# A change to a kernel

A Trainium2 kernel in raw Bass. Each change is traced through the code before it is run; then its result is given, and at the end why.

## The inputs

From the reference program:

~~~python
D_MODEL = 1024
BATCH = 1
SEQ = 512
DEPTH = 1
DEC_BATCH = 8
DEC_SEQ = 16
PAST_LEN = 256
CHUNK = 64
N_META = 16
META_CHUNK = -1
Q_BLOCK = 128
D_CONV = D_MODEL
CONV_W = 3
N_HEADS = 8
D_QK = 64
D_V = 2 * D_QK
D_ATTN = N_HEADS * D_V
PROJ_SIZES = (D_CONV, D_CONV, D_CONV, N_HEADS * 2 * D_QK, N_HEADS * 2 * D_QK, D_ATTN, D_MODEL, D_MODEL)
PROJ_SPLITS = (D_CONV, 2 * D_CONV, 3 * D_CONV, 3 * D_CONV + N_HEADS * 2 * D_QK, 3 * D_CONV + N_HEADS * 4 * D_QK, 3 * D_CONV + N_HEADS * 4 * D_QK + D_ATTN, 3 * D_CONV + N_HEADS * 4 * D_QK + D_ATTN + D_MODEL)
D_PROJ = 3 * D_CONV + N_HEADS * 4 * D_QK + D_ATTN + 2 * D_MODEL
N_GROUPS = 4
EXP_PER_GROUP = 8
N_EXPERTS = N_GROUPS * EXP_PER_GROUP
TOP_K_INNER = 2
D_EXPERT = D_MODEL // 4
ALPHA = (2.0 * DEPTH) ** 0.25
BETA = (8.0 * DEPTH) ** -0.25
LN_EPS = 1e-5
RMS_EPS = 1e-5
kernel_name = 'hybrid_conv_diffattn_hmoe_stream_step'
_drawn_inputs = setup_inputs
def setup_inputs(seed: int = 0) -> dict:
    key = jax.random.key(seed)
    ks = jax.random.split(key, 24)
    nrm = jax.random.normal
    f32 = jnp.float32
    return {
        'x_prompt': nrm(ks[0], (BATCH, SEQ, D_MODEL), f32),
        'x_sample': nrm(ks[1], (DEC_BATCH, DEC_SEQ, D_MODEL), f32),
        'cache_k': nrm(ks[2], (DEPTH, DEC_BATCH, N_META + PAST_LEN, N_HEADS, 2 * D_QK), f32),
        'cache_v': nrm(ks[3], (DEPTH, DEC_BATCH, N_META + PAST_LEN, N_HEADS, D_V), f32),
        'state_conv': nrm(ks[4], (DEPTH, DEC_BATCH, CONV_W - 1, D_CONV), f32),
        'meta_tokens': nrm(ks[5], (N_META, D_MODEL), f32),
        'w_in': nrm(ks[6], (DEPTH, D_MODEL, D_PROJ), f32) * D_MODEL ** -0.5,
        'conv_w': nrm(ks[7], (DEPTH, CONV_W, D_CONV), f32) * CONV_W ** -0.5,
        'lambda_qk': nrm(ks[8], (DEPTH, 4, D_QK), f32) * 0.1,
        'subln_g': 1.0 + 0.02 * nrm(ks[9], (DEPTH, D_V), f32),
        'w_branch': nrm(ks[10], (DEPTH, 2, D_CONV, D_MODEL), f32) * D_CONV ** -0.5,
        'w_out': nrm(ks[11], (DEPTH, D_MODEL, D_MODEL), f32) * (D_MODEL ** -0.5 * BETA),
        'ln1_g': 1.0 + 0.02 * nrm(ks[12], (DEPTH, D_MODEL), f32),
        'ln1_b': 0.02 * nrm(ks[13], (DEPTH, D_MODEL), f32),
        'w_group': nrm(ks[14], (DEPTH, D_MODEL, N_GROUPS), f32) * D_MODEL ** -0.5,
        'b_group': 0.01 * nrm(ks[15], (DEPTH, N_GROUPS), f32),
        'w_router': nrm(ks[16], (DEPTH, D_MODEL, N_EXPERTS), f32) * D_MODEL ** -0.5,
        'b_router': 0.01 * nrm(ks[17], (DEPTH, N_EXPERTS), f32),
        'w_gate_up': nrm(ks[18], (DEPTH, N_EXPERTS, D_MODEL, 2 * D_EXPERT), f32) * D_MODEL ** -0.5,
        'w_down': nrm(ks[19], (DEPTH, N_EXPERTS, D_EXPERT, D_MODEL), f32) * (D_EXPERT ** -0.5 * BETA),
        'ln2_g': 1.0 + 0.02 * nrm(ks[20], (DEPTH, D_MODEL), f32),
        'ln2_b': 0.02 * nrm(ks[21], (DEPTH, D_MODEL), f32),
    }
def setup_inputs(seed=0):
    import zlib
    import numpy as np
    out = dict(_drawn_inputs(seed))
    spreads = {}
    factors = {'subln_g': 6.148, 'b_group': 174.034, 'b_router': 8.0, 'ln2_g': 25.573, 'ln2_b': 23.831}
    for name, (base, spread) in spreads.items():
        noise = np.random.default_rng([zlib.crc32(name.encode()), seed]).standard_normal(out[name].shape)
        drawn = base * np.exp(spread * noise) if base else spread * noise
        out[name] = jnp.asarray(drawn.astype(out[name].dtype))
    for name, factor in factors.items():
        out[name] = (out[name] * factor).astype(out[name].dtype)
    return out
~~~

## The kernel

This version passes the check below. Parts that the changes do not touch are left out, as marked.

~~~python
from contextlib import ExitStack
import concourse.bass as bass
import numpy as np
from concourse import mybir
F32 = mybir.dt.float32
F32R = mybir.dt.float32r
U32 = mybir.dt.uint32
I32 = mybir.dt.int32
ALU = mybir.AluOpType
ACT = mybir.ActivationFunctionType
AX = mybir.AxisListType
P = 128
D = 1024
KT = D // P
META, SEQ, STREAMS, NEW, PAST = 16, 512, 8, 16, 256
SAMPLE = STREAMS * NEW
T = META + SEQ + SAMPLE
TOK = SEQ + SAMPLE
HALF = T // 2
TB = TOK // P
# ... lines 21 to 24 left out
OWN = 2
# ... lines 26 to 29 left out
MASKED = -1e30
EXPERTS, PER_GROUP, GROUPS = 32, 8, 4
DE = 256
SPARE = (2 * TOK) // (P + 1)
BLOCKS = EXPERTS + SPARE
# ... lines 35 to 37 left out
UNITS = ["h", "cg", "bg", "gc", "ga", "k", "v", "q"]
NU = len(UNITS)
C_ID, C_SPREAD, C_MASK, C_UPPER = 0, 128, 384, 640
C_GROUP, C_EXPERT, C_BLOCK, C_FIRST, C_SIGN, C_TOKEN, C_COLUMN = 768, 800, 832, 848, 880, 881, 892
# ... lines 42 to 61 left out
def wait(eng, sem, value):
    if not isinstance(value, int) or value > 0:
        eng.wait_ge(sem, value)
def slab(nc, ctx, name, floats):
    base = (nc.sbuf_base + 31) // 32 * 32
    ctx.enter_context(nc.sbuf_tensor(name, [P, floats], F32))
    return lambda name, shape, dt, at: nc.alloc_sbuf_tensor_at(name, shape, dt, offset=base + 4 * at)
def project_and_attend(nc, d, keep):
    with ExitStack() as ctx:
        sb = lambda name, shape, dt=F32: ctx.enter_context(nc.sbuf_tensor(name, shape, dt))
        pb = lambda name, shape: ctx.enter_context(nc.psum_tensor(name, shape, F32))
        sem = lambda name: ctx.enter_context(nc.semaphore(name))
        yc, ya, const = keep["yc"], keep["ya"], keep["const"]
# ... lines 75 to 83 left out
        at = (OWN + 1) * (STREAMS * P + P)
# ... lines 85 to 121 left out
        s = {n: sem("a_" + n) for n in names}
        x_in = [sem("a_x_in0"), sem("a_x_in1")]
        w_in_sem = [sem("a_w_in0"), sem("a_w_in1")]
        gate_stored = [sem("a_gate_stored0"), sem("a_gate_stored1")]
        gate_in = [sem("a_gate_in0"), sem("a_gate_in1")]
        evicted = [sem("a_evicted0"), sem("a_evicted1")]
# ... lines 128 to 150 left out
        def columns(u, half):
            first, w = (0, HALF) if UNITS[u] in ("h", "cg", "k", "v") else (META, TOK // 2)
# ... lines 153 to 156 left out
        def _(sp):
            sp.dma_start(const[:], d["const"][:, 0:C_COLUMN]).then_inc(s["const_in"], 16)
            sp.dma_start(meta_rows, d["meta_tokens"]).then_inc(s["meta_in"], 16)
            for b in range(TB):
# ... lines 161 to 163 left out
                if b == 0:
                    sp.dma_start(state_rows, d["state_conv"][0].rearrange("s j d -> (s j) d")).then_inc(s["state_in"], 16)
                    sp.dma_start(lam_in[:], d["lambda_qk"].rearrange("l a b -> l (a b)").to_broadcast((P, 256))).then_inc(s["lam_in_sem"], 16)
# ... lines 167 to 211 left out
        def _(pe):
            pe.wait_ge(s["const_in"], 16)
            for f in range(2 * TB + 2):
                b, half = divmod(f, 2)
                rows, w = (x_rows[b % 2], P) if b < TB else (meta_rows, META)
# ... lines 217 to 380 left out
        def _(act):
            act.wait_ge(s["lam_sums"], 1)
            act.activation(lam[:, 2:4], lam[:, 0:2], ACT.Exp).then_inc(s["lam_exp"], 1)
            for f in range(2 * TB + 2):
                b, half = divmod(f, 2)
                w, at = (P, META + P * b) if b < TB else (META, 0)
                bank = (bank_t, bank_o)[f % 2][:].rearrange("p (k c) -> p k c", k=4)
                act.wait_ge(s["turned"], f + 1)
                act.copy(x_hi[:, 4 * half:4 * half + 4, at:at + w], bank[:, :, 0:w]).then_inc(s["turned_hi"], 1)
# ... lines 390 to 443 left out
            def take_output(i, n, first, w):
                act.wait_ge(s["o_full"], fill_o(i, n) + 1)
                act.copy(ya[:, bass.ds(i - 1, 1), first:first + w].rearrange("p a t -> p (a t)"), bank_o[:, 0:w])
                act.activation(square[:, first:first + w], bank_o[:, 0:w], ACT.Square).then_inc(s["o_free"], 1)
            def take_rows(i, n):
                if n == 0:
                    wait(act, s["kv_stored"], 96 * i)
                rows = (k_rows, v_rows)[n]
                act.wait_ge(s["t_full"], rows_t(i, n) + 1)
                act.copy(rows[:, 0:QB, :], bank_t[:].rearrange("p (t c) -> p t c", c=P)).then_inc(s["t_free"], 1)
                act.wait_ge(s["r_full"], 2 * i + n + 1)
                act.copy(rows[:, 4, :], bank_r[:, 0:P])
                act.copy(rows[0:META, 5, :], bank_r[0:META, P:2 * P]).then_inc(s["r_free"], 1)
                act.wait_ge(s["t_free"], rows_t(i, n) + 1)
                act.wait_ge(s["r_free"], 2 * i + n + 1)
                for which in ("kv"[n],):
                    out = d["new_" + which + "_prompt"][0, 0, :, bass.ds(i, 1), :].rearrange("t a c -> t (a c)")
                    act.dma_start(out[0:META, :], rows[0:META, 5, :]).then_inc(s["kv_stored"], 16)
                    act.dma_start(out[META:META + SEQ, :].rearrange("(b p) c -> p b c", p=P), rows[:, 0:QB, :]).then_inc(s["kv_stored"], 16)
                    out = d["new_" + which + "_sample"][0, :, :, bass.ds(i, 1), :].rearrange("s q a c -> (s q) (a c)")
                    act.dma_start(out, rows[:, 4, :]).then_inc(s["kv_stored"], 16)
# ... lines 465 to 543 left out
        def _(v):
# ... lines 545 to 556 left out
            v.sem_inc(s["lam_sums"], 1)
# ... lines 558 to 564 left out
            for f in range(2 * TB + 2):
                b, half = divmod(f, 2)
                w, at = (P, META + P * b) if b < TB else (META, 0)
                bank = (bank_t, bank_o)[f % 2][:].rearrange("p (k c) -> p k c", k=4)
                v.wait_ge(s["turned_hi"], f + 1)
                v.tensor_tensor(x_lo[:, 4 * half:4 * half + 4, at:at + w], bank[:, :, 0:w],
                                x_hi[:, 4 * half:4 * half + 4, at:at + w].bitcast(F32), ALU.subtract).then_inc(s["turned_lo"], 1)
            v.drain()
            v.sem_inc(s["o_free"], 1)
            v.wait_ge(s["taps_in"], 16 * KT)
            v.wait_ge(s["hist_done"], 1)
            def split(i, u, pair=None):
                n = NU * i + u if pair is None else 2 * pair + u
                v.wait_ge(s["split_hi"], n + 1)
                v.tensor_tensor(w_lo[:, u % 2], w_raw[:, u % 2], w_hi[:, u % 2].bitcast(F32), ALU.subtract).then_inc(s["split_lo"], 1)
            def evict_cg(i):
                n = NU * i + 1
                for half in range(2):
# ... lines 583 to 585 left out
                    v.tensor_tensor(u_buf[:, lo:hi], bank_u[half][:, 0:HALF], h_buf[:, lo:hi], ALU.mult).then_inc(evicted[half], 1)
# ... lines 587 to 603 left out
            def evict_bg(i):
                n = NU * i + 2
                for half in range(2):
                    w = TOK // 2
                    v.wait_ge(s["half_done"], 2 * n + half + 1)
                    v.tensor_tensor(yc[:, bass.ds(i, 1), w * half:w * (half + 1)].rearrange("p a t -> p (a t)"),
                                    bank_u[half][:, 0:w], conv[:, w * half:w * (half + 1)], ALU.mult).then_inc(evicted[half], 1)
# ... lines 611 to 614 left out
            def maximum(i, n, w):
                for m in range(2):
# ... lines 617 to 626 left out
                    v.tensor_scalar(neg_max[:, m:m + 1], neg_max[:, m:m + 1], -SCALE, None, ALU.mult).then_inc(max_ready[m], 1)
            def spread_rows(i):
# ... lines 629 to 635 left out
                v.sem_inc(s["spread_ready"], 1)
# ... lines 637 to 642 left out
            def combine_maps(i, b):
# ... lines 644 to 651 left out
                v.scalar_tensor_tensor(mix[:, b % 2, 0:w], prob[:, 1, 0:w], inv[:, 2:3], mix[:, b % 2, 0:w], ALU.mult, ALU.add).then_inc(s["mix_ready"], 1)
# ... lines 653 to 660 left out
            def split_conv():
                for k in range(KT):
                    v.wait_ge(s["yc_hi_done"], k + 1)
                    v.tensor_tensor(x_lo[:, k, 0:TOK], yc[:, k], x_hi[:, k, 0:TOK].bitcast(F32), ALU.subtract).then_inc(s["yc_lo_done"], 1)
            def split_head(k):
                v.wait_ge(s["ya_hi_done"], k + 1)
                v.tensor_tensor(ya_lo[:, k], ya[:, k], ya_hi[:, k].bitcast(F32), ALU.subtract).then_inc(s["ya_lo_done"], 1)
            def evict_branch(br, m, par):
                n = BRANCH[br] + m
                v.wait_ge(s["gate_ready"], KT * br + m + 1)
                for half in range(2):
                    cols = slice(TOK // 2 * half, TOK // 2 * (half + 1))
                    v.wait_ge(s["half_done"], 2 * n + half + 1)
                    to = one(yc, m, cols) if br == 0 else gated[:, cols]
                    v.tensor_tensor(to, bank_u[half][:, 0:TOK // 2], gate[:, par, cols], ALU.mult).then_inc(evicted[half], 1)
            def lay_out_q(i):
                for half in range(2):
                    v.wait_ge(evicted[half], NU * i + 8)
                for m in range(2):
                    r = slice(64 * m, 64 * m + 64)
# ... lines 681 to 721 left out
            def second_branch(q, par, end):
# ... lines 723 to 729 left out
                v.tensor_tensor(one(yc, m), gated, one(yc, m), ALU.add).then_inc(s["merged_done"], 1)
                v.wait_ge(s["merged_hi"], m + 1)
                v.tensor_tensor(one(x_lo, m), one(yc, m), one(x_hi, m).bitcast(F32), ALU.subtract)
# ... lines 733 to 739 left out
def moments(v, pre, stats, mv, scratch, steps):
# ... lines 741 to 745 left out
    v.tensor_scalar(scratch[:, 2:3], mv[:, 0:1], -1.0, None, ALU.mult).then_inc(steps[0], 1)
def scale_shift(v, out, centered_rows, scratch, gain, shift, n, steps):
    v.wait_ge(steps[1], n)
    v.reciprocal(scratch[:, 1:2], scratch[:, 0:1])
    v.drain()
    v.scalar_tensor_tensor(centered_rows, centered_rows, scratch[:, 1:2], gain, ALU.mult, ALU.mult)
    v.drain()
    return v.tensor_tensor(out, centered_rows, shift, ALU.add)
def route(nc, d, keep):
    with ExitStack() as ctx:
        sb = lambda name, shape, dt=F32: ctx.enter_context(nc.sbuf_tensor(name, shape, dt))
        pb = lambda name: ctx.enter_context(nc.psum_tensor(name, [P, 512], F32))
        sem = lambda name: ctx.enter_context(nc.semaphore("r_" + name))
        m_hi, m_lo, const, h = keep["x_hi"], keep["x_lo"], keep["const"], keep["h"]
        weights, eid = keep["weights"], keep["eid"]
        ident = const[:, C_ID:C_ID + P]
# ... lines 762 to 765 left out
        pre, hT = free[:, 0:2 * D].rearrange("p (b n) -> p b n", n=D), free[:, 2 * D:3 * D].rearrange("p (k c) -> p k c", k=KT)
        ln_g, ln_b = free[:, 3 * D:4 * D], free[:, 4 * D:5 * D]
        w_router, b_router = sb("w_router_sb", [P, KT, 36]), sb("b_router_sb", [P, 36])
        stats, mv, scratch, eps = sb("stats", [P, 12]), sb("mv", [P, 2]), sb("scratch1", [P, 4]), sb("eps1", [P, 1])
        logits = sb("logits", [P, TB, 36])
        group8, top8, idx8 = sb("group8", [P, TB, 8]), sb("top8", [P, TB, 8]), sb("idx8", [P, TB, 8], U32)
        pick_f = sb("pick_f", [P, 4, TB])
        masked, offm = sb("masked", [P, TB, EXPERTS]), sb("offm", [P, TB, EXPERTS])
        first, second, both = (sb(n, [P, TB, EXPERTS]) for n in ("first", "second", "both"))
        shifted, expd = sb("shifted", [P, TB, 8]), sb("expd", [P, TB, 8])
        soft = sb("soft", [P, 6, TB])
        ones, zeros = sb("ones1", [P, P]), sb("zeros1", [P, EXPERTS])
# ... lines 778 to 783 stand in the diff
        over = sb("over", [P, TB, EXPERTS])
        ahead = sb("ahead", [P, TB + 1, EXPERTS])
        choice_f, above = sb("choice_f", [P, BLOCKS]), sb("above", [P, BLOCKS])
        choice, token = keep["choice"], keep["token"]
        slot_f = sb("slot_f", [P, 2, TB])
        bank = [[pb(f"rbank{a}{b}") for b in range(2)] for a in range(2)]
        bank_h = [pb("bank_h0"), pb("bank_h1")]
        bank_l, bank_c = pb("bank_l"), pb("bank_c")
        w_loaded = keep["w_out_in"]
# ... lines 793 to 799 stand in the diff
        def _(sp):
            for k in range(KT):
                if k >= 2:
                    sp.wait_ge(split_lo, k - 1)
                    sp.dma_start(w_raw[:, k % 2], d["w_out"][0, P * k:P * (k + 1), :]).then_inc(w_loaded[k % 2], 16)
                if 2 <= k < 4:
                    sp.dma_start(x_rows[:, k - 2], d["x_prompt"][0, P * (k - 2):P * (k - 1), :]).then_inc(x_loaded[k - 2], 16)
                if k == 3:
                    sp.dma_start(column[:], d["const"][:, C_COLUMN:C_END]).then_inc(small_in, 16)
                    sp.dma_start(ln_g, d["ln1_g"].to_broadcast((P, D))).then_inc(small_in, 16)
                    sp.dma_start(ln_b, d["ln1_b"].to_broadcast((P, D))).then_inc(small_in, 16)
                    sp.dma_start(b_router[:, 0:4], d["b_group"].to_broadcast((P, 4))).then_inc(small_in, 16)
                    sp.dma_start(b_router[:, 4:36], d["b_router"].to_broadcast((P, 32))).then_inc(small_in, 16)
                    sp.dma_start(w_router[:, :, 0:4], d["w_group"][0].rearrange("(k p) n -> p k n", p=P)).then_inc(small_in, 16)
                    sp.dma_start(w_router[:, :, 4:36], d["w_router"][0].rearrange("(k p) n -> p k n", p=P)).then_inc(small_in, 16)
# ... lines 815 to 827 left out
            sp.wait_ge(out_done, TB)
# ... lines 829 to 833 left out
        def _(pe):
            def out_rows(b):
                wait(pe, taken, b - 1)
                for k in range(KT):
                    pe.wait_ge(split_lo, k + 1)
                    rows = slice(P * b, P * (b + 1))
                    for strip in range(2):
                        out, cols = bank[b % 2][strip][:], slice(512 * strip, 512 * (strip + 1))
                        pe.matmul(out, m_hi[:, k, rows], w_hi[:, k, cols], start=(k == 0), stop=False)
                        pe.matmul(out, m_hi[:, k, rows], w_lo[:, k, cols], start=False, stop=False)
                        last = pe.matmul(out, m_lo[:, k, rows], w_hi[:, k, cols], start=False, stop=(k == KT - 1))
                last.then_inc(out_done, 1)
            def router(b):
# ... lines 847 to 849 left out
                    last = pe.transpose(bank_h[k // 4][:, P * (k % 4):P * (k % 4 + 1)], h[:, b, P * k:P * (k + 1)], ident)
                    if k % 4 == 3:
                        last.then_inc(h_turned, 1)
                pe.wait_ge(h_taken, 2 * b + 2)
                if b == 0:
                    pe.wait_ge(small_in, SMALL)
                for k in range(KT):
                    last = pe.matmul(bank_l[:, 64 * b:64 * b + 36], hT[:, k, :], w_router[:, k, :], start=(k == 0), stop=(k == KT - 1))
                last.then_inc(logits_done, 1)
            for b in range(TB + 1):
                if b < TB:
# ... lines 861 to 867 stand in the diff
            last = pe.matmul(bank_c[:, 256:256 + EXPERTS * TB], ones[:], flat, start=True, stop=True)
# ... lines 869 to 874 stand in the diff
        def _(act):
            for k in range(KT):
                act.wait_ge(w_loaded[k % 2], 16 * (k // 2 + 1))
                act.copy(w_hi[:, k], w_raw[:, k % 2]).then_inc(split_hi, 1)
            act.wait_ge(consts_done, 1)
            for b in range(TB):
                center(act, pre[:, b % 2, :], pre[:, b % 2, :], mv, scratch, eps, b + 1, (var_ready, root_done))
                for half in range(2):
                    act.wait_ge(h_turned, 2 * b + half + 1)
                    wait(act, logits_done, b)
                    act.copy(hT[:, 4 * half:4 * half + 4, :], bank_h[half][:].rearrange("p (k c) -> p k c", k=4)).then_inc(h_taken, 1)
            up_raw, down_raw, (up_hi, _), (down_hi, _) = keep["up_raw"][0], keep["down_raw"][0], keep["up_parts"], keep["down_parts"]
            act.wait_ge(out_done, TB)
            act.wait_ge(keep["up_in"][0], 16)
            for x in range(4):
                act.copy(up_hi[:, 2 * x:2 * x + 2, :], up_raw[:, 2 * x:2 * x + 2, :]).then_inc(keep["up_hi_done"], 1)
# ... lines 891 to 900 stand in the diff
                g.wait_ge(keep["up_hi_done"], x + 1)
                g.tensor_tensor(up_lo[:, t, :], keep["up_raw"][0][:, t, :], up_hi[:, t, :].bitcast(F32), ALU.subtract).then_inc(keep["up_lo_done"], 1)
# ... lines 903 to 908 stand in the diff
            v.memset(zeros[:], 0.0)
# ... lines 910 to 915 stand in the diff
            v.wait_ge(small_in, SMALL)
            for b in range(TB):
                v.wait_ge(out_done, b + 1)
                v.wait_ge(x_loaded[b % 2], 16 * (b // 2 + 1))
                p = pre[:, b % 2, :]
                for strip in range(2):
                    cols = slice(512 * strip, 512 * (strip + 1))
                    last = v.scalar_tensor_tensor(p[:, cols], x_rows[:, b % 2, cols], ALPHA, bank[b % 2][strip][:], ALU.mult, ALU.add)
                last.then_inc(taken, 1)
# ... lines 925 to 978 stand in the diff
            v.tensor_copy(ahead[:, 1:TB + 1, :], bank_c[:, 256:256 + EXPERTS * TB].rearrange("p (b e) -> p b e", b=TB))
            v.drain()
            for b in range(1, TB):
# ... lines 982 to 993 stand in the diff
            v.drain()
            v.scalar_tensor_tensor(tmp, starts, float(EXPERTS - 1), const[:, C_EXPERT:C_EXPERT + EXPERTS], ALU.add, ALU.subtract)
            v.tensor_scalar(offm[:], over[:], float(P), float(P), ALU.is_ge, ALU.mult)
            v.drain()
            v.tensor_tensor(offm[:], offm[:], per_expert[:, 2:3, :].to_broadcast((P, TB, EXPERTS)), ALU.mult)
            v.tensor_tensor(over[:], over[:], const[:, C_FIRST:C_FIRST + EXPERTS].rearrange("p (a e) -> p a e", a=1).to_broadcast((P, TB, EXPERTS)), ALU.add)
            v.drain()
            v.tensor_tensor(offm[:], offm[:], over[:], ALU.add)
            v.drain()
            for n, hot in enumerate((first, second)):
                v.tensor_tensor(masked[:], hot[:], offm[:], ALU.mult)
                v.drain()
                v.tensor_reduce(slot_f[:, n, :], masked[:], AX.X, ALU.add)
                v.drain()
            all_slots = slot_f[:].rearrange("p n b -> p (n b)")
            v.tensor_scalar(block_f[:], all_slots, 1.0 / P, -(P - 1) / 2 / P, ALU.mult, ALU.add)
            v.drain()
            for shift in (ROUND, -ROUND):
                v.tensor_scalar(block_f[:], block_f[:], shift, None, ALU.add)
# ... lines 1013 to 1022 stand in the diff
            v.tensor_reduce(eid_f[:, 0:SPARE], compare[:], AX.X, ALU.add)
            v.drain()
            v.tensor_scalar(eid_f[:, 0:SPARE], eid_f[:, 0:SPARE], float(EXPERTS - 1), None, ALU.min)
            v.tensor_copy(eid_f[:, SPARE:SPARE + 1], per_expert[0:1, 3, EXPERTS - 1:EXPERTS])
            v.drain()
            v.tensor_copy(eid[:], eid_f[:])
            v.wait_ge(table_done, 1)
            v.tensor_scalar(above[:], bank_h[0][:, 0:BLOCKS], 0.0, float(NONE), ALU.is_equal, ALU.mult)
            v.drain()
            v.scalar_tensor_tensor(choice_f[:], bank_h[0][:, 0:BLOCKS], -1.0, above[:], ALU.add, ALU.add)
            v.drain()
            v.tensor_copy(choice[:], choice_f[:])
            v.tensor_scalar(above[:], choice_f[:], float(TOK), -float(TOK), ALU.is_ge, ALU.mult)
            v.drain()
            v.tensor_tensor(choice_f[:], choice_f[:], above[:], ALU.add)
            v.drain()
            v.tensor_copy(token[:], choice_f[:])
def run_experts(nc, d, keep):
    with ExitStack() as ctx:
        sb = lambda name, shape, dt=F32: ctx.enter_context(nc.sbuf_tensor(name, shape, dt))
        pb = lambda name: ctx.enter_context(nc.psum_tensor(name, [P, 512], F32))
        sem = lambda name: ctx.enter_context(nc.semaphore("e_" + name))
        const, eid = keep["const"], keep["eid"]
        ident = const[:, C_ID:C_ID + P]
        up_raw, down_raw, (up_hi, up_lo), (down_hi, down_lo) = keep["up_raw"], keep["down_raw"], keep["up_parts"], keep["down_parts"]
        rows, y_rows = keep["rows"], keep["y_rows"]
# ... lines 1049 to 1052 left out
        bank_g = [pb("bank_g0"), pb("bank_g1")]
        bank_x = [pb("bank_x0"), pb("bank_x1")]
        bank_a = pb("bank_a")
        bank_d = [pb("bank_d0"), pb("bank_d1")]
        two = lambda n: [sem(n + "0"), sem(n + "1")]
# ... lines 1058 to 1066 stand in the diff
            j = j0
            while j < j1 and (j < 3 or j == j0):
                body(j, j // 2, j % 2, j == j0, j == j1 - 1)
                j += 1
            pairs = (j1 - 1 - j) // 2
# ... lines 1072 to 1076 left out
        def all_blocks(eng, stretch):
            stretch(0, EXPERTS)
            spare = eng.value_load(eid[0:1, SPARE:SPARE + 1], min_val=0, max_val=SPARE)
            with eng.If(spare > 0):
                stretch(EXPERTS, BLOCKS)
        @block.sync
        def _(sp):
            def body(j, n, par, first, last):
                if not isinstance(j, int) and keep["spare"]:
                    e = sp.value_load(eid[0:1, bass.ds(j - EXPERTS, 1)], min_val=0, max_val=EXPERTS - 1)
                elif keep["spare"]:
                    e = sp.value_load(eid[0:1, j - EXPERTS:j - EXPERTS + 1], min_val=0, max_val=EXPERTS - 1)
# ... lines 1089 to 1096 left out
                wait(sp, down_lo_done, 2 * j - 2)
                sp.dma_start(down_raw[par][:], down).then_inc(down_in[par], 16)
            def stretch(j0, j1):
                keep["spare"] = j0 > 0
                run(sp, body, j0, j1)
# ... lines 1102 to 1108 stand in the diff
                                     in_offset=bass.IndirectOffsetOnAxis(ap=token[:, j:j + 1], axis=0),
                                     bounds_check=TOK - 1, oob_is_err=False).then_inc(rows_in[j % 2], 16)
            def scatter(j):
                g.wait_ge(y_left, j + 1)
                g.wait_ge(y_right, j + 1)
# ... lines 1114 to 1129 left out
        def _(pe):
            def turn_rows(j, n, par):
                pe.wait_ge(rows_in[par], 16 * (n + 1))
                for half in range(2):
                    wait(pe, x_lo_done, 2 * j - 1 + half)
                    for k in range(4):
                        kk = 4 * half + k
                        last = pe.transpose(bank_x[half][:, P * k:P * (k + 1)], rows[:, par, P * kk:P * (kk + 1)], ident)
                    last.then_inc(x_turned, 1)
            def gate_up(j, par):
                pe.wait_ge(x_lo_done, 2 * j + 2)
                wait(pe, act_done, j - 1)
                for k in range(KT):
# ... lines 1143 to 1147 left out
                    if k % 2 == 1:
                        last.then_inc(up_used, 1)
# ... lines 1150 to 1155 left out
            def down(j, par):
# ... lines 1157 to 1159 left out
                for k in range(2):
                    pe.wait_ge(down_lo_done, 2 * j + k + 1)
                    for strip in range(2):
                        cols = slice(512 * strip, 512 * (strip + 1))
# ... lines 1164 to 1166 left out
                    last.then_inc(down_used, 1)
            def body(j, n, par, first, last):
# ... lines 1169 to 1171 left out
                if not first:
# ... lines 1173 to 1180 left out
        def _(act):
            def split_up(j, n, par):
                act.wait_ge(up_in[par], 16 * (n + 1))
                for x in range(4):
                    wait(act, up_used, 4 * j - 3 + x)
                    act.copy(up_hi[:, 2 * x:2 * x + 2, :], up_raw[par][:, 2 * x:2 * x + 2, :]).then_inc(up_hi_done, 1)
            def split_down(j, n, par):
                act.wait_ge(down_in[par], 16 * (n + 1))
                for x in range(2):
                    wait(act, down_used, 2 * j - 3 + x)
                    act.copy(down_hi[:, par, x, :], down_raw[par][:, x, :]).then_inc(down_hi_done, 1)
            def take_rows(j, par):
                for half in range(2):
                    act.wait_ge(x_turned, 2 * j + half + 1)
                    act.copy(xT_hi[:, par, 4 * half:4 * half + 4, :], bank_x[half][:].rearrange("p (k c) -> p k c", k=4)).then_inc(x_hi_done, 1)
            def store(j, par, n):
                act.wait_ge(down_used, 2 * j + 2)
                wait(act, y_stored[par], 16 * n)
                act.copy(y_rows[:, par, 0:512], bank_d[0][:]).then_inc(y_left, 1)
            def body(j, n, par, first, last):
# ... lines 1201 to 1206 left out
                act.wait_ge(up_used, 4 * j + 4)
                wait(act, act_done, j)
                act.activation(silu[:], bank_g[par][:, 0:DE], ACT.Silu).then_inc(silu_done, 1)
                if not first:
# ... lines 1211 to 1214 left out
                if j0 > 0:
                    split_up(j0, j0 // 2, 0)
                take_rows(j0, 0)
                run(act, body, j0, j1)
                store(j1 - 1, (j1 - 1) % 2, (j1 - 1) // 2)
# ... lines 1220 to 1226 stand in the diff
                    s = slice(2 * x, 2 * x + 2)
                    v.tensor_tensor(up_lo[:, s, :], up_raw[par][:, s, :], up_hi[:, s, :].bitcast(F32), ALU.subtract).then_inc(up_lo_done, 1)
            def take_rows(j, par):
                for half in range(2):
                    v.wait_ge(x_hi_done, 2 * j + half + 1)
                    s = slice(4 * half, 4 * half + 4)
                    v.tensor_tensor(xT_lo[:, par, s, :], bank_x[half][:].rearrange("p (k c) -> p k c", k=4), xT_hi[:, par, s, :].bitcast(F32),
                                    ALU.subtract).then_inc(x_lo_done, 1)
            def store(j, par, n):
                v.wait_ge(down_used, 2 * j + 2)
                wait(v, y_stored[par], 16 * n)
                v.tensor_copy(y_rows[:, par, 512:D], bank_d[1][:]).then_inc(y_right, 1)
            def body(j, n, par, first, last):
                if not last:
                    take_rows(j + 1, 1 - par)
                for x in range(0 if isinstance(j, int) and j == 0 else 2):
                    v.wait_ge(down_hi_done, 2 * j + x + 1)
                    v.tensor_tensor(down_lo[:, par, x, :], down_raw[par][:, x, :], down_hi[:, par, x, :].bitcast(F32), ALU.subtract).then_inc(down_lo_done, 1)
# ... lines 1245 to 1248 left out
                v.tensor_tensor(act_rows[:], silu[:], bank_g[par][:, DE:2 * DE], ALU.mult).then_inc(act_done, 1)
                if not first:
                    store(j - 1, 1 - par, n if par else n - 1)
                v.wait_ge(a_hi_done, j + 1)
                v.tensor_tensor(aT_lo[:], bank_a[:, 0:2 * P].rearrange("p (k c) -> p k c", k=2), aT_hi[:].bitcast(F32), ALU.subtract).then_inc(a_lo_done, 1)
# ... lines 1254 to 1260 left out
def combine(nc, d, keep):
    with ExitStack() as ctx:
        sb = lambda name, shape, dt=F32: ctx.enter_context(nc.sbuf_tensor(name, shape, dt))
        sem = lambda name: ctx.enter_context(nc.semaphore("c_" + name))
        h, weights, const = keep["h"], keep["weights"], keep["const"]
        ident = const[:, C_ID:C_ID + P]
# ... lines 1267 to 1272 left out
        picked_in = [[sem(f"picked_in{b}{n}") for n in range(2)] for b in range(TB)]
        small_in, summed, var_ready, centered, scaled, y_ready, y_stored, consts_done, diag_ready = (sem(n) for n in (
            "small_in", "summed", "var_ready", "centered", "scaled", "y_ready", "y_stored", "consts_done", "diag_ready"))
        block = ctx.enter_context(nc.Block())
        @block.sync
        def _(sp):
            for b in range(TB):
                for n in range(2):
                    sp.dma_start(picked[:, b, n, :], d["y_choice"][TOK * n + P * b:TOK * n + P * (b + 1), :]).then_inc(picked_in[b][n], 16)
                if b == 0:
                    sp.dma_start(ln_g[:], d["ln2_g"].to_broadcast((P, D))).then_inc(small_in, 16)
                    sp.dma_start(ln_b[:], d["ln2_b"].to_broadcast((P, D))).then_inc(small_in, 16)
# ... lines 1285 to 1290 left out
        def _(pe):
            strips = [slice(512 * x, 512 * (x + 1)) for x in range(2)]
# ... lines 1293 to 1295 left out
            pe.wait_ge(consts_done, 1)
# ... lines 1297 to 1309 left out
        def _(act):
            act.wait_ge(consts_done, 1)
# ... lines 1312 to 1315 left out
        def _(g):
            g.wait_ge(small_in, 32)
            for b in range(TB - 1):
                y = picked[:, b, 0, :]
                g.wait_ge(scaled, b + 1)
                g.tensor_tensor(y, y, ln_b[:], ALU.add).then_inc(y_ready, 1)
        @block.vector
        def _(v):
            def sums(b):
                y = bank_y[b % 4][:]
                v.wait_ge(summed, b + 1)
                if b >= BY_PE:
                    y = picked[:, b, 0, :]
                    v.scalar_tensor_tensor(y, h[:, b, :], ALPHA, bank_y[b % 4][:], ALU.mult, ALU.add)
                    v.drain()
                moments(v, y, stats[:, b, :], mv[:, b, :], scratch[:, b, :], (var_ready, centered))
            def finish(b):
                y = picked[:, b, 0, :]
                v.wait_ge(centered, b + 1)
                v.reciprocal(scratch[:, b, 1:2], scratch[:, b, 0:1])
# ... lines 1336 to 1339 left out
                else:
                    v.drain()
                    v.wait_ge(y_ready, TB - 1)
                    v.tensor_tensor(y, y, ln_b[:], ALU.add).then_inc(y_ready, 1)
            v.memset(eps[:], EPS)
            v.tensor_scalar(diag_alpha[:], ident, ALPHA, None, ALU.mult).then_inc(consts_done, 1)
# ... lines 1346 to 1355 left out
def program(nc, d):
    with ExitStack() as ctx:
        sb = lambda name, shape, dt=F32: ctx.enter_context(nc.sbuf_tensor(name, shape, dt))
        x_place = slab(nc, ctx, "x_slab", 2 * KT * T)
        x_hi, x_lo = x_place("x_hi", [P, KT, T], F32R, 0), x_place("x_lo", [P, KT, T], F32R, KT * T)
        keep = {"x_hi": x_hi, "x_lo": x_lo, "const": sb("const_sb", [P, C_COLUMN]), "yc": sb("yc", [P, KT, TOK]), "ya": sb("ya", [P, KT, TOK]),
                "weights": sb("weights", [P, 2, TB]), "eid": sb("eid", [1, SPARE + 1], I32),
                "choice": sb("choice", [P, BLOCKS], U32), "token": sb("token", [P, BLOCKS], U32)}
# ... lines 1364 to 1367 left out
        sem = lambda name: ctx.enter_context(nc.semaphore(name))
        keep["w_out_raw"] = sb("w_out_raw", [P, 2, D])
        for name in ("w_out_in", "up_in", "down_in"):
            keep[name] = [sem(name + "0"), sem(name + "1")]
        for name in ("up_hi_done", "up_lo_done", "down_hi_done", "down_lo_done"):
            keep[name] = sem(name)
# ... lines 1374 to 1405 left out
~~~

## The check

Each version is built for the chip and then run in the instruction-level simulator with its race detector on. The run must end, and the outputs must be finite and agree with the reference within bounds. A version can fail by a data race, a semaphore race, a deadlock, NaN or inf, wrong values, a read of memory that it has not written, or a refusal by the build. The simulator fills memory that was never written with NaN and refuses most reads of bytes that still belong to an earlier tile. The race detector takes semaphore waits and drains, with what follows from them, as order. Queue order serves between TensorE's matmuls and transposes, except in the row-tile case below; on another engine it does not order a compute instruction's write after an earlier compute instruction's read, whatever the distance. It also counts as data races, when nothing orders them, two engines on one PSUM bank and 32-partition quadrant, reads included; two matmuls from different row tiles of one tiling mode into one bank and quadrant; and two Pool instructions in which different Q7 cores both read or both write the same 16 partitions, the cores being counted from each operand's start partition. A wait on an engine's compute instruction covers its earlier compute instructions. Most reads of SBUF or PSUM bytes last written under another tensor's name are refused, padding included.

## Change 1, to the kernel above

~~~diff
--- before.py
+++ after.py
@@ -778,6 +778,7 @@
         per_expert = sb("per_expert", [P, 6, EXPERTS])
         compare = sb("compare", [1, SPARE, EXPERTS])
         eid_f = sb("eid_f", [1, SPARE + 1])
+        above_count = sb("above_count", [P, EXPERTS, TB - 1])
         column, choice_id = sb("column", [P, P]), sb("choice_id", [P, 2 * TB])
         place, of_block = sb("place", [P, 2 * TB, P]), sb("of_block", [P, 2 * TB, BLOCKS])
         place_f, block_f = sb("place_f", [P, 2 * TB]), sb("block_f", [P, 2 * TB])
@@ -793,7 +794,7 @@
         x_loaded, h_stored = ([sem(f"{n}{x}") for x in range(2)] for n in ("x_loaded", "h_stored"))
         small_in, split_hi, split_lo, out_done, taken = (sem(n) for n in ("small_in", "split_hi", "split_lo", "out_done", "taken"))
         var_ready, root_done, h_ready, h_turned, h_taken, logits_done = (sem(n) for n in ("var_ready", "root_done", "h_ready", "h_turned", "h_taken", "logits_done"))
-        shifted_ready, exp_ready, both_ready, counted, placed, table_done, consts_done = (sem(n) for n in ("shifted_ready", "exp_ready", "both_ready", "counted", "placed", "table_done", "consts_done"))
+        shifted_ready, exp_ready, both_ready, counted, slots_ready, placed, blocks_placed, table_done, consts_done = (sem(n) for n in ("shifted_ready", "exp_ready", "both_ready", "counted", "slots_ready", "placed", "blocks_placed", "table_done", "consts_done"))
         block = ctx.enter_context(nc.Block())
         SMALL = 16 * 7
         @block.sync
@@ -861,7 +862,7 @@
                     out_rows(b)
                 if b > 0:
                     router(b - 1)
-            pe.wait_ge(both_ready, 1)
+            pe.wait_ge(both_ready, 2)
             pe.wait_ge(consts_done, 1)
             flat = both[:].rearrange("p b e -> p (b e)")
             pe.matmul(bank_c[:, 0:EXPERTS * TB], const[:, C_UPPER:C_UPPER + P], flat, start=True, stop=True)
@@ -869,6 +870,7 @@
             last.then_inc(counted, 1)
             for c in range(2 * TB):
                 pe.wait_ge(placed, c + 1)
+                pe.wait_ge(blocks_placed, c + 1)
                 last = pe.matmul(bank_h[0][:, 0:BLOCKS], place[:, c, :], of_block[:, c, :], start=(c == 0), stop=(c == 2 * TB - 1))
             last.then_inc(table_done, 1)
         @block.scalar
@@ -891,10 +893,12 @@
             act.wait_ge(keep["down_in"][0], 16)
             for x in range(2):
                 act.copy(down_hi[:, 0, x, :], down_raw[:, x, :]).then_inc(keep["down_hi_done"], 1)
-            act.wait_ge(shifted_ready, 1)
+            act.wait_ge(shifted_ready, 2)
             act.activation(expd[:], shifted[:], ACT.Exp).then_inc(exp_ready, 1)
         @block.gpsimd
         def _(g):
+            g.wait_ge(out_done, TB)
+            g.memset(keep["rows"][:], 0.0)
             (up_hi, up_lo), (down_hi, down_lo) = keep["up_parts"], keep["down_parts"]
             for x in range(4):
                 t = slice(2 * x, 2 * x + 2)
@@ -903,6 +907,10 @@
             for x in range(2):
                 g.wait_ge(keep["down_hi_done"], x + 1)
                 g.tensor_tensor(down_lo[:, 0, x, :], keep["down_raw"][0][:, x, :], down_hi[:, 0, x, :].bitcast(F32), ALU.subtract).then_inc(keep["down_lo_done"], 1)
+            g.wait_ge(slots_ready, 1)
+            for c in range(2 * TB):
+                g.tensor_scalar(of_block[:, c, :], column[:, 0:BLOCKS], block_f[:, c:c + 1], choice_id[:, c:c + 1],
+                                ALU.is_equal, ALU.mult).then_inc(blocks_placed, 1)
         @block.vector
         def _(v):
             v.memset(ones[:], 1.0)
@@ -910,6 +918,7 @@
             v.memset(eps[:], EPS).then_inc(consts_done, 1)
             v.tensor_scalar(choice_id[:], const[:, C_TOKEN:C_TOKEN + 2 * TB], 1.0, None, ALU.add)
             v.memset(group8[:], MASKED)
+            v.memset(shifted[:, :, 5:8], 0.0)
             for k in range(KT):
                 v.wait_ge(split_hi, k + 1)
                 v.tensor_tensor(w_lo[:, k], w_raw[:, k % 2], w_hi[:, k].bitcast(F32), ALU.subtract).then_inc(split_lo, 1)
@@ -925,54 +934,48 @@
                 v.drain()
                 moments(v, p, stats, mv[:], scratch, (var_ready, root_done))
                 scale_shift(v, h[:, b, :], p, scratch, ln_g, ln_b, b + 1, (var_ready, root_done)).then_inc(h_ready, 1)
-            v.wait_ge(logits_done, TB)
-            v.tensor_tensor(logits[:], bank_l[:, 0:64 * TB].rearrange("p (b c) -> p b c", b=TB)[:, :, 0:36],
-                            b_router[:].rearrange("p (a c) -> p a c", a=1).to_broadcast((P, TB, 36)), ALU.add)
-            v.drain()
-            v.tensor_copy(group8[:, :, 0:GROUPS], logits[:, :, 0:GROUPS])
-            v.drain()
-            for b in range(TB):
-                v.max(top8[:, b, :], group8[:, b, :])
-            v.drain()
-            for b in range(TB):
-                v.max_index(idx8[:, b, :], top8[:, b, :], group8[:, b, :])
-            v.drain()
-            v.tensor_copy(pick_f[:, 0, :], idx8[:, :, 0])
-            v.tensor_tensor(shifted[:, :, 0:GROUPS], logits[:, :, 0:GROUPS], top8[:, :, 0:1].to_broadcast((P, TB, GROUPS)), ALU.subtract)
-            v.drain()
-            for b in range(TB):
-                v.tensor_scalar(masked[:, b, :], const[:, C_GROUP:C_GROUP + EXPERTS], pick_f[:, 0, b:b + 1], None, ALU.is_equal)
-            v.drain()
-            v.tensor_scalar(offm[:], masked[:], -MASKED, MASKED, ALU.mult, ALU.add)
-            v.tensor_tensor(masked[:], masked[:], logits[:, :, GROUPS:GROUPS + EXPERTS], ALU.mult)
-            v.drain()
-            v.tensor_tensor(masked[:], masked[:], offm[:], ALU.add)
-            v.drain()
-            for b in range(TB):
-                v.max(top8[:, b, :], masked[:, b, :])
-            v.drain()
-            for b in range(TB):
-                v.max_index(idx8[:, b, :], top8[:, b, :], masked[:, b, :])
-            v.drain()
-            v.tensor_copy(pick_f[:, 1, :], idx8[:, :, 0])
-            v.tensor_copy(pick_f[:, 2, :], idx8[:, :, 1])
-            v.memset(shifted[:, :, 5:8], 0.0)
-            v.tensor_tensor(shifted[:, :, 4:5], top8[:, :, 1:2], top8[:, :, 0:1], ALU.subtract).then_inc(shifted_ready, 1)
-            v.drain()
-            for n, hot in enumerate((first, second)):
-                for b in range(TB):
-                    v.tensor_scalar(hot[:, b, :], const[:, C_EXPERT:C_EXPERT + EXPERTS], pick_f[:, 1 + n, b:b + 1], None, ALU.is_equal)
-            v.drain()
-            v.tensor_tensor(both[:], first[:], second[:], ALU.add).then_inc(both_ready, 1)
-            v.wait_ge(exp_ready, 1)
-            v.tensor_reduce(soft[:, 0, :], expd[:, :, 0:GROUPS], AX.X, ALU.add)
-            v.tensor_scalar(soft[:, 1, :], expd[:, :, 4], 1.0, None, ALU.add)
-            v.drain()
-            v.tensor_tensor(soft[:, 2, :], soft[:, 0, :], soft[:, 1, :], ALU.mult)
-            v.drain()
-            v.reciprocal(weights[:, 0, :], soft[:, 2, :])
-            v.drain()
-            v.tensor_tensor(weights[:, 1, :], weights[:, 0, :], expd[:, :, 4], ALU.mult)
+            def pick(b0, b1):
+                n, at = b1 - b0, slice(b0, b1)
+                v.wait_ge(logits_done, b1)
+                v.tensor_tensor(logits[:, at, :], bank_l[:, 64 * b0:64 * b1].rearrange("p (b c) -> p b c", b=n)[:, :, 0:36],
+                                b_router[:].rearrange("p (a c) -> p a c", a=1).to_broadcast((P, n, 36)), ALU.add)
+                v.drain()
+                v.tensor_copy(group8[:, at, 0:GROUPS], logits[:, at, 0:GROUPS])
+                v.drain()
+                for b in range(b0, b1):
+                    v.max(top8[:, b, :], group8[:, b, :])
+                v.drain()
+                for b in range(b0, b1):
+                    v.max_index(idx8[:, b, :], top8[:, b, :], group8[:, b, :])
+                v.drain()
+                v.tensor_copy(pick_f[:, 0, at], idx8[:, at, 0])
+                v.tensor_tensor(shifted[:, at, 0:GROUPS], logits[:, at, 0:GROUPS], top8[:, at, 0:1].to_broadcast((P, n, GROUPS)), ALU.subtract)
+                v.drain()
+                for b in range(b0, b1):
+                    v.tensor_scalar(masked[:, b, :], const[:, C_GROUP:C_GROUP + EXPERTS], pick_f[:, 0, b:b + 1], None, ALU.is_equal)
+                v.drain()
+                v.tensor_scalar(offm[:, at, :], masked[:, at, :], -MASKED, MASKED, ALU.mult, ALU.add)
+                v.tensor_tensor(masked[:, at, :], masked[:, at, :], logits[:, at, GROUPS:GROUPS + EXPERTS], ALU.mult)
+                v.drain()
+                v.tensor_tensor(masked[:, at, :], masked[:, at, :], offm[:, at, :], ALU.add)
+                v.drain()
+                for b in range(b0, b1):
+                    v.max(top8[:, b, :], masked[:, b, :])
+                v.drain()
+                for b in range(b0, b1):
+                    v.max_index(idx8[:, b, :], top8[:, b, :], masked[:, b, :])
+                v.drain()
+                v.tensor_copy(pick_f[:, 1, at], idx8[:, at, 0])
+                v.tensor_copy(pick_f[:, 2, at], idx8[:, at, 1])
+                v.drain()
+                for x, hot in enumerate((first, second)):
+                    for b in range(b0, b1):
+                        v.tensor_scalar(hot[:, b, :], const[:, C_EXPERT:C_EXPERT + EXPERTS], pick_f[:, 1 + x, b:b + 1], None, ALU.is_equal)
+                v.drain()
+                v.tensor_tensor(both[:, at, :], first[:, at, :], second[:, at, :], ALU.add).then_inc(both_ready, 1)
+                v.tensor_tensor(shifted[:, at, 4:5], top8[:, at, 1:2], top8[:, at, 0:1], ALU.subtract).then_inc(shifted_ready, 1)
+            pick(0, TB - 1)
+            pick(TB - 1, TB)
             v.wait_ge(counted, 1)
             n_blocks, tmp, ends, starts = (per_expert[:, x, :] for x in range(1, 5))
             v.memset(ahead[:, 0, :], 0.0)
@@ -982,12 +985,12 @@
                 v.tensor_tensor(ahead[:, b + 1, :], ahead[:, b + 1, :], ahead[:, b, :], ALU.add)
                 v.drain()
             counts = ahead[:, TB, :]
-            v.tensor_scalar(n_blocks, counts, float(P), None, ALU.is_gt)
+            v.tensor_tensor(above_count[:], counts.rearrange("p (a e) -> p e a", a=1).to_broadcast((P, EXPERTS, TB - 1)),
+                            const[:, C_FIRST + 1:C_FIRST + TB].rearrange("p (a x) -> p a x", a=1).to_broadcast((P, EXPERTS, TB - 1)), ALU.is_gt)
             v.tensor_tensor(over[:], bank_c[:, 0:EXPERTS * TB].rearrange("p (b e) -> p b e", b=TB), ahead[:, 0:TB, :], ALU.add)
             v.drain()
-            for x in range(2, TB):
-                v.scalar_tensor_tensor(n_blocks, counts, float(P * x), n_blocks, ALU.is_gt, ALU.add)
-                v.drain()
+            v.tensor_reduce(n_blocks, above_count[:], AX.X, ALU.add)
+            v.drain()
             v.tensor_tensor_scan(ends, n_blocks, zeros[:], 0.0, ALU.add, ALU.add)
             v.drain()
             v.tensor_tensor(starts, ends, n_blocks, ALU.subtract)
@@ -1013,10 +1016,18 @@
                 v.drain()
             v.scalar_tensor_tensor(place_f[:], block_f[:], -float(P), all_slots, ALU.mult, ALU.add)
             v.drain()
+            v.sem_inc(slots_ready, 1)
             for c in range(2 * TB):
-                v.tensor_scalar(place[:, c, :], column[:], place_f[:, c:c + 1], None, ALU.is_equal)
-                v.tensor_scalar(of_block[:, c, :], column[:, 0:BLOCKS], block_f[:, c:c + 1], choice_id[:, c:c + 1],
-                                ALU.is_equal, ALU.mult).then_inc(placed, 1)
+                v.tensor_scalar(place[:, c, :], column[:], place_f[:, c:c + 1], None, ALU.is_equal).then_inc(placed, 1)
+            v.wait_ge(exp_ready, 1)
+            v.tensor_reduce(soft[:, 0, :], expd[:, :, 0:GROUPS], AX.X, ALU.add)
+            v.tensor_scalar(soft[:, 1, :], expd[:, :, 4], 1.0, None, ALU.add)
+            v.drain()
+            v.tensor_tensor(soft[:, 2, :], soft[:, 0, :], soft[:, 1, :], ALU.mult)
+            v.drain()
+            v.reciprocal(weights[:, 0, :], soft[:, 2, :])
+            v.drain()
+            v.tensor_tensor(weights[:, 1, :], weights[:, 0, :], expd[:, :, 4], ALU.mult)
             v.tensor_tensor(compare[:], per_expert[0:1, 3:4, :].to_broadcast((1, SPARE, EXPERTS)),
                             const[0:1, C_BLOCK:C_BLOCK + SPARE].rearrange("p (j a) -> p j a", a=1).to_broadcast((1, SPARE, EXPERTS)), ALU.is_le)
             v.drain()
@@ -1058,9 +1069,9 @@
         rows_in, y_stored = two("rows_in"), two("y_stored")
         up_in, down_in, up_hi_done, up_lo_done, down_hi_done, down_lo_done = (
             keep[n] for n in ("up_in", "down_in", "up_hi_done", "up_lo_done", "down_hi_done", "down_lo_done"))
-        (rows_clear, up_used, down_used, x_turned, x_hi_done, x_lo_done,
+        (up_used, down_used, x_turned, x_hi_done, x_lo_done,
          silu_done, act_done, a_turned, a_hi_done, a_lo_done, y_left, y_right) = (sem(n) for n in (
-             "rows_clear", "up_used", "down_used", "x_turned",
+             "up_used", "down_used", "x_turned",
              "x_hi_done", "x_lo_done", "silu_done", "act_done", "a_turned", "a_hi_done", "a_lo_done", "y_left", "y_right"))
         block = ctx.enter_context(nc.Block())
         def run(eng, body, j0, j1):
@@ -1102,7 +1113,6 @@
             all_blocks(sp, stretch)
         @block.gpsimd
         def _(g):
-            g.wait_ge(rows_clear, 1)
             def gather(j):
                 wait(g, x_turned, 2 * (j - 1))
                 g.indirect_dma_start(out=rows[:, j % 2, :], out_offset=None, in_=d["h_rows"],
@@ -1220,7 +1230,6 @@
             all_blocks(act, stretch)
         @block.vector
         def _(v):
-            v.memset(rows[:], 0.0).then_inc(rows_clear, 1)
             def split_up(j, par):
                 for x in range(4):
                     v.wait_ge(up_hi_done, 4 * j + x + 1)
~~~

### Trace

1. Hunks in order.
- H1: new SBUF tensor `above_count` [128, 32, 4].
- H2: new semaphores `slots_ready`, `blocks_placed`.
- H3: the TensorE wait on `both_ready` goes from 1 to 2.
- H4: TensorE also waits `blocks_placed >= c + 1` before each table matmul into `bank_h[0]`.
- H5: the ScalarE wait on `shifted_ready` goes to 2; GpSimd waits `out_done >= TB` and clears `keep["rows"]`.
- H6: GpSimd writes `of_block` after `slots_ready`.
- H7: the memset of `shifted[:, :, 5:8]` moves to the start of the VectorE block.
- H8: routing becomes `pick(0, 4)` and `pick(4, 5)`; it reads `bank_l` after `logits_done >= b1`; the softmax tail is removed here.
- H9: `n_blocks` comes from `above_count` and `const[:, C_FIRST + 1:C_FIRST + TB]`.
- H10: `slots_ready` is raised; `placed` moves onto the `place` write; the softmax tail lands here.
- H11 to H13: `rows_clear`, its wait and the VectorE memset leave `run_experts`.

2. Constants. TOK = 512 + 128 = 640, TB = 5, SPARE = 1280 // 129 = 9, BLOCKS = 41. `bank_l` is [128, 512] fp32, 2048 bytes per partition: exactly one PSUM bank. `above_count` takes 32 × 4 × 4 = 512 bytes per partition; the total cannot be formed from the printed lines.

3. H8, writes to `bank_l`. `router(b)` issues `pe.matmul(bank_l[:, 64 * b:64 * b + 36], hT[:, k, :], w_router[:, k, :], ...)` for k = 0..7, then `last.then_inc(logits_done, 1)`.
- b = 0: columns 0..35, `logits_done` becomes 1.
- b = 2: columns 128..163, value 3.
- b = 3: columns 192..227, value 4.
- b = 4: columns 256..291, value 5.
The stationary operand `hT[:, k, :]` has 128 columns, so each matmul writes all 128 partitions, all four quadrants of the one bank.

4. H8, reads of `bank_l`. The old code waited `logits_done >= 5` before its only read. Now `pick(0, 4)` waits `v.wait_ge(logits_done, b1)` with b1 = 4 and reads `bank_l[:, 0:256]`, 36 columns of each 64, on all 128 partitions. The columns are disjoint from 256..291, but the bank and the quadrants are the same as those of `router(4)`.

5. Is the read in `pick(0, 4)` ordered after the matmuls of `router(4)`? VectorE's waits before the read are `small_in`, `split_hi`, `out_done` up to 5, `x_loaded`, `root_done` up to 5 and `logits_done >= 4`. TensorE's loop runs trips b = 0..5: trip 4 issues `out_rows(4)` then `router(3)`, and trip 5 issues `router(4)`. So `out_done = 5` and `logits_done = 4` both come from instructions ahead of `router(4)`. ScalarE raises `root_done` for b = 4 in `center`, before its `hT` copies for that b, so it carries nothing from the `router(4)` matmuls, which wait on those copies. The read is not ordered after them.

6. Are the matmuls of `router(4)` ordered after the read? They wait `pe.wait_ge(h_taken, 2 * b + 2)`, value 10. ScalarE raises `h_taken` after `h_turned >= 9, 10` and `logits_done >= 4`. The `h_turned` counts come from the transposes of `h[:, 4]`. Lines 847 to 849, ahead of those transposes, are left out and unchanged by the diff. The only increments VectorE makes after the read are `both_ready`, `shifted_ready`, `slots_ready` and `placed`; TensorE waits on `both_ready` only after the whole router loop. `h_ready = 5` is raised before the read, so no wait on it covers the read. No edge runs in either direction.

7. Consequence. The Trainium skill, page "PSUM — Partial Sum Buffer", states that two engines on one bank and quadrant collide even at disjoint columns, and that PSUM must be guarded by bank and quadrant, not by address. The check counts such a pair as a data race. The absence of order does not depend on timing, so the pair is unordered on every schedule: VectorE read of `bank_l[:, 0:256]` against TensorE writes to `bank_l[:, 256:292]`.

8. Inside `pick`. Each write is followed by `v.drain()` before its reader. The first `top8` write is read by `max_index` and the `shifted` subtract; three drains stand before `top8` is rewritten. The last instruction of `pick(0, 4)` reads `top8[:, 0:4]`; `pick(4, 5)` writes `top8[:, 4]` only, a disjoint slice. `both_ready` and `shifted_ready` each get two increments from VectorE, and both waits ask for the full 2. No fault here.

9. H7. The memset of `shifted[:, :, 5:8]` precedes both `shifted_ready` increments, and a wait on an engine's compute instruction covers its earlier compute ones. Columns 0..3 and 4 are written for b = 0..3 and b = 4. The Exp reads only written bytes.

10. H5, the `rows` clear. GpSimd may write SBUF. The allocation of `keep["rows"]` is left out, so whether it shares bytes with something still live after `out_done = 5` cannot be read from the printed lines. This memset comes earlier in the run than step 7's pair and stays an open possibility, not a finding.

11. H11 to H13. With `rows_clear` gone, the gathers into `rows` need order after the memset. Within `route`, `blocks_placed` covers the earlier memset, then `table_done` carries it to VectorE. The first gather also reads `token`, written by the last VectorE instruction of `route` with no increment, so order rests on the crossing between blocks, for `token` and `rows` alike.

12. H6, H4, H10. `v.drain()` precedes `v.sem_inc(slots_ready, 1)`, so `block_f` and `choice_id` are complete, and `column` is covered by VectorE's wait on `small_in`. All GpSimd operands are in SBUF and start at partition 0, so each core keeps its own 16 partitions. The writes `of_block[:, c, :]` are disjoint for c = 0..9. `placed` and `blocks_placed` each reach 10, matching TensorE's last wait of 10. VectorE only reads `column` alongside. Whether the builder accepts two pointer scalars on GpSimd, the Trainium skill does not say; a refusal is possible but not shown.

13. H9. The old sum counted `counts > 128`, 256, 384, 512. The new one compares with `const` columns 849..852. `over` adds `C_FIRST` columns as each expert's first slot, which suggests 128 × e, giving 128..512; the table itself is left out. The reduce over the last axis of 4 follows a drain.

14. H10, softmax tail. `exp_ready` needs `shifted_ready = 2`, raised earlier, so no cycle forms. `expd` and `soft` are untouched in between, and drains separate each write from its read.

15. Weighing. The unordered pair on `bank_l` in steps 5 to 7 is certain on every schedule. A build refusal of the GpSimd `tensor_scalar` and an aliasing fault at the `rows` memset are only possible and rest on unseen lines. The forecast is a data race: VectorE's first read in `pick(0, TB - 1)` against the matmuls of `router(4)` in the same PSUM bank.

Verdict before the run: it fails with a data race (chance of passing: 4 in 100).

### Result

The version failed with a data race.

~~~text
PsumBankConflict: PSUM bank conflict (core 0): PE WRITE(bank_l) and the earlier DVE READ(bank_l) both use PSUM bank 6, partitions 0-31, and nothing orders them: the earlier instruction is DVE instruction #845 and engine PE is only synchronized with DVE instructions through #844.
Prior Instruction I-4393 : DVE TensorTensor wait:S[r_logits_done]>=4 out=[dt.float32@logits_set:[[180, 128], [1, 144]]] in=[dt.float32@bank_l_set:[[512, 128], [64, 4], [1, 36]], dt.float32@b_router_sb_set:[[36, 128], [0, 4], [1, 36]]] op=AluOpType.add 
Current Instruction I-4140 :  PE Matmult wait:S[r_h_taken]>=10 out=[dt.float32@bank_l_set+256:[[512, 128], [1, 36]]] in=[dt.float32@w_router_sb_set:[[288, 128], [1, 36]], dt.float32@ya_set+2048:[[5120, 128], [1, 128]]] start_tensor_calc=True stop_tensor_calc=False tile_size=(128, 128) tile_position=(0, 0) 
~~~

## Trying a fix

Steps 4 to 7 found this: DVE #845 is `pick(0, TB - 1)` reading `bank_l` at `r_logits_done` >= 4; the PE Matmult at `bank_l+256` is `router(4)`, held only by `r_h_taken` >= 10. Separate banks cure it without delaying either side; `bank_c` is idle until `both_ready` 2.

~~~diff
--- before.py
+++ after.py
@@ -856,5 +856,5 @@
                     pe.wait_ge(small_in, SMALL)
                 for k in range(KT):
-                    last = pe.matmul(bank_l[:, 64 * b:64 * b + 36], hT[:, k, :], w_router[:, k, :], start=(k == 0), stop=(k == KT - 1))
+                    last = pe.matmul((bank_l if b < TB - 1 else bank_c)[:, 64 * b:64 * b + 36], hT[:, k, :], w_router[:, k, :], start=(k == 0), stop=(k == KT - 1))
                 last.then_inc(logits_done, 1)
             for b in range(TB + 1):
@@ -938,5 +938,5 @@
                 n, at = b1 - b0, slice(b0, b1)
                 v.wait_ge(logits_done, b1)
-                v.tensor_tensor(logits[:, at, :], bank_l[:, 64 * b0:64 * b1].rearrange("p (b c) -> p b c", b=n)[:, :, 0:36],
+                v.tensor_tensor(logits[:, at, :], (bank_l if b1 < TB else bank_c)[:, 64 * b0:64 * b1].rearrange("p (b c) -> p b c", b=n)[:, :, 0:36],
                                 b_router[:].rearrange("p (a c) -> p a c", a=1).to_broadcast((P, n, 36)), ALU.add)
                 v.drain()
~~~

`router(4)` now writes `bank_c[:, 256:292]`, and `pick(4, 5)` reads it at `logits_done` 5. The count matmuls reuse `bank_c` only after `both_ready` 2, raised behind that read, and start with fresh accumulation. No space or semaphore is added. The remaining risks are an overlap at the moved `keep["rows"]` memset and the crossing between blocks, either of which the first stop could hide. Chance of passing: 82 in 100.

The patched version passed the check.

The run confirms that the patch cures the fault in the simulator; the patched version was not run on a chip. It adds no order and gives up no part of the change: the overlap of `pick(0, TB - 1)` with `router(4)` stays.

## Why change 1 failed

The rule that decides the case is in the message and in the Trainium skill, page "PSUM — Partial Sum Buffer": two engines on one bank and quadrant collide even at disjoint columns. In the earlier passing kernel, `v.wait_ge(logits_done, TB)` stood ahead of the only read of `bank_l`.

On a chip, harm comes whenever the two accesses overlap in time: the page gives a `PSUM_COLLISION` error and mostly wrong data for the reader.

The trace in hindsight. Steps 5 to 7 decided it. Step 8 is false in "three drains stand before `top8` is rewritten": the first write is followed by six drains before the second `v.max`, and its last read, the `shifted` subtract, by four. Step 6 rested on the left-out lines ahead of the transposes; the message confirms that they give no cover. Step 13 inferred the table at `C_FIRST`. The patched version keeps the `rows` memset, the GpSimd `tensor_scalar`, the removal of `rows_clear` and the `above_count` comparison, so the doubts of steps 10 to 13 are settled for the build and the simulator only.

To carry over. When a read of matmul results is moved ahead to overlap later matmuls, list every write still outstanding to the same PSUM bank and quadrant at the new wait value; disjoint columns do not separate two engines.
